# A change to a kernel

A Trainium2 kernel in raw Bass. Each change is traced through the code before it is run; then its result is given, and at the end why.

## The inputs

From the reference program:

~~~python
D_MODEL = 1024
BATCH = 1
SEQ = 256
DEPTH = 2
GRID_W = 64
NA_HEADS = 8
NA_HEAD_DIM = 64
NA_WIDTH = NA_HEADS * NA_HEAD_DIM
NA_ROWS = 8
NA_COLS = 16
Q_BLOCK_COLS = 16
KEY_BAND_COLS = Q_BLOCK_COLS + NA_COLS
N_COL_BLOCKS = GRID_W // Q_BLOCK_COLS
F_GROUPS = 4
F_GROUP_DIM = 128
F_WIDTH = F_GROUPS * F_GROUP_DIM
IN_COLS = 3 * NA_WIDTH + F_WIDTH + 2 * D_MODEL
D_FF = 2816
RMS_EPS = 1e-6
HEAD_DIM = 64
ROT_DIM = HEAD_DIM // 4
ROPE_THETA = 500000.0
NORM_EPS = 1e-6
Q_BLOCK = 128
SB_HEADS = 4
NSA_HEADS = 8
NSA_GROUPS = 2
NSA_HPG = NSA_HEADS // NSA_GROUPS
NSA_CMP_LEN = 32
NSA_CMP_STRIDE = 16
NSA_CMP_HIDDEN = 2 * HEAD_DIM
NSA_SEL_LEN = 64
NSA_SEL_N = 16
NSA_WINDOW = 512
NSA_FORCED_SCORE = 1.0e4
DSA_HEADS = 4
DSA_IDX_HEADS = 8
DSA_IDX_DIM = 32
DSA_IDX_ROT = DSA_IDX_DIM // 4
DSA_TOPK = 256
SB_W = SB_HEADS * HEAD_DIM
NSA_QW = NSA_HEADS * HEAD_DIM
NSA_KVW = NSA_GROUPS * HEAD_DIM
DSA_QW = DSA_HEADS * HEAD_DIM
D_IN = sum(IN_WIDTHS)
def setup_inputs(seed=0):
    out = dict(first_inputs(seed))
    for name, value in second_inputs(seed + 1).items():
        if name != "x":
            out[name + "_2"] = value
    return out
def setup_inputs(seed=0):
    import zlib
    import numpy as np
    out = dict(_drawn_inputs(seed))
    spreads = {}
    factors = {'ffn1_norm_2': 3.031,
     'nsa_q_norm_2': 8.0,
     'nsa_k_norm_2': 8.0,
     'dsa_q_norm_2': 8.0,
     'dsa_k_norm_2': 8.0,
     'ffn2_norm_2': 4.496}
    for name, (base, spread) in spreads.items():
        noise = np.random.default_rng([zlib.crc32(name.encode()), seed]).standard_normal(out[name].shape)
        drawn = base * np.exp(spread * noise) if base else spread * noise
        out[name] = jnp.asarray(drawn.astype(out[name].dtype))
    for name, factor in factors.items():
        out[name] = (out[name] * factor).astype(out[name].dtype)
    return out
~~~

## The kernel

This version passes the check below. Parts that the changes do not touch are left out, as marked.

~~~python
from contextlib import ExitStack
import numpy as np
from concourse import mybir
F32 = mybir.dt.float32
F32R = mybir.dt.float32r
ACT = mybir.ActivationFunctionType
ALU = mybir.AluOpType
AX = mybir.AxisListType
P = 128
D = 1024
KD = D // P
T = 256
TT = T // P
DFF = 2816
FC = DFF // P
LAYERS = 2
HALF = 512
CH = 1024
SLOT = 3 * CH
EPS = 1e-6
MASKED = -1.0e30
NA_HEADS, DH = 8, 64
NA_W = NA_HEADS * DH
F_GROUPS, F_DIM = 4, 128
GRID_W, NA_ROWS, NA_COLS = 64, 8, 16
SCALE = DH ** -0.5
PAIRS = NA_HEADS // 2
MIX1_SLOTS = 16
SB_HEADS, NSA_HEADS, NSA_GROUPS, DSA_HEADS = 4, 8, 2, 4
IDX_HEADS, IDX_DIM, TOPK = 8, 32, 64
CMP_LEN, CMP_STRIDE = 32, 16
NCMP = T // CMP_STRIDE - CMP_LEN // CMP_STRIDE + 1
CB = 16
MIX2_SLOTS = 22
class Stream:
    def __init__(self, nc, sb, sem, dram):
        self.nc, self.dram = nc, dram
        self.raw = [sb("w_raw_front", [P, 2, 2 * CH], F32), sb("w_raw_back", [P, 2, CH], F32)]
        self.hi = [sb("w_hi_front", [P, 2, 2 * CH], F32R), sb("w_hi_back", [P, 2, CH], F32R)]
        self.lo = [sb("w_lo_front", [P, 2, 2 * CH], F32R), sb("w_lo_back", [P, 2, CH], F32R)]
        self.loaded = [[sem(f"w_{part}_loaded{i}") for i in range(2)] for part in ("front", "back")]
        self.hi_done = [sem("w_front_hi"), sem("w_back_hi")]
        self.split = [sem("w_front_split"), sem("w_back_split")]
        self.used = [sem("w_front_used"), sem("w_back_used")]
    def load(self, sp, part, slot, parity):
        sp.wait_ge(self.split[part], slot + 1)
        at = slice(0, 2 * CH) if part == 0 else slice(2 * CH, SLOT)
        sp.dma_start(self.raw[part][:, parity], self.dram[slot][:, at]).then_inc(
            self.loaded[part][parity], 16)
    def load_slots(self, sp, first, count):
        with sp.Fori(0, count // 2) as i:
            for k in range(2):
                self.load(sp, 0, first + 2 * i + k + 1, 1 - k)
                self.load(sp, 1, first + 2 * i + k, k)
    def round_hi(self, act, part, base, slot):
        parity = slot % 2
        act.wait_ge(self.loaded[part][parity], 8 * (base + slot - parity) + 16)
        act.wait_ge(self.used[part], (base + slot) * (2 - part) + 2 - part)
        self.nc.scalar.copy(self.hi[part][:, parity], self.raw[part][:, parity]).then_inc(
            self.hi_done[part], 1)
    def feed(self, act, base, slot):
        self.round_hi(act, 0, base, slot + 1)
        self.round_hi(act, 1, base, slot)
    def rest(self, eng, part, slot, parity):
        eng.wait_ge(self.hi_done[part], slot + 1)
        eng.wait_ge(self.split[part], slot + 2)
        eng.tensor_tensor(
            self.lo[part][:, parity], self.raw[part][:, parity],
            self.hi[part][:, parity].bitcast(F32), ALU.subtract).then_inc(self.split[part], 1)
    def rest_half(self, eng, slot, parity, c, done):
        eng.wait_ge(self.hi_done[0], slot + 1)
        eng.wait_ge(self.split[0], slot + 2)
        at = slice(c * CH, (c + 1) * CH)
        eng.tensor_tensor(
            self.lo[0][:, parity, at], self.raw[0][:, parity, at],
            self.hi[0][:, parity, at].bitcast(F32), ALU.subtract).then_inc(done, 1)
    def split_pair(self, dve, base, slot):
        self.rest(dve, 0, base + slot + 1, (slot + 1) % 2)
        self.rest(dve, 1, base + slot, slot % 2)
    def chunk(self, pe, base, slot, c):
        part = c // 2
        if c != 1:
            pe.wait_ge(self.split[part], base + slot + 3)
        return self.parts(slot, c)
    def parts(self, slot, c):
        part = c // 2
        at = slice((c % 2) * CH, (c % 2) * CH + CH)
        return self.hi[part][:, slot % 2, at], self.lo[part][:, slot % 2, at]
    def taken(self, last, c):
        last.then_inc(self.used[c // 2], 1)
    def wait_taken(self, eng, base, slot, c):
        if c == 2:
            eng.wait_ge(self.used[1], base + slot + 3)
        else:
            eng.wait_ge(self.used[0], (base + slot) * 2 + 4 + c + 1)
class State:
    pass
class Marks:
    def __init__(self, sem, prefix, totals):
        self.sem = {name: sem(prefix + name) for name in totals}
        self.totals = totals
        self.made = {name: 0 for name in totals}
    def inc(self, instruction, name):
        self.made[name] += 1
        instruction.then_inc(self.sem[name], 1)
    def need(self, eng, layer, name, k):
        eng.wait_ge(self.sem[name], layer * self.totals[name] + k)
    def after(self, eng, name):
        eng.wait_ge(self.sem[name], self.made[name])
    def check(self):
        assert all(self.made[n] == LAYERS * self.totals[n] for n in self.totals), {
            n: (self.made[n], self.totals[n]) for n in self.totals
            if self.made[n] != LAYERS * self.totals[n]}
def product(nc, out, a, b, start, stop):
    (ah, al), (bh, bl) = a, b
    nc.tensor.matmul(out, ah, bl, start=start, stop=False)
    nc.tensor.matmul(out, al, bh, start=False, stop=False)
    return nc.tensor.matmul(out, ah, bh, start=False, stop=stop)
def shared_state(nc, sb, ps, sem):
# ... lines 120 to 129 left out
    with ExitStack() as own:
        s.xlh = own.enter_context(nc.sbuf_tensor("xt_lo_hi", [P, KD, 2, T], F32R))
# ... lines 132 to 139 left out
    with ExitStack() as own:
        s.hh = own.enter_context(nc.sbuf_tensor("hidden_hi", [P, 2, T], F32R))
        s.hl = own.enter_context(nc.sbuf_tensor("hidden_lo", [P, 2, T], F32R))
# ... lines 143 to 145 left out
    s.py = [ps(f"ps_y{i}", [P, HALF], F32) for i in range(4)]
# ... lines 147 to 170 left out
SUMS = ((0, 1), (1, 2), (2, 4), (4, 6), (6, 8))
SUM_OF = (0, 1, 2, 2, 3, 3, 4, 4)
NS = len(SUMS)
def y_region(s, c0, c1):
    at = (c0 % 2) * T
    return s.py[c0 // 2][:, at:at + (c1 - c0) * T]
def fetch_table(s, n, func, k):
    s.nc.scalar.wait_ge(s.table_in, 2 * n + k + 1)
    s.nc.scalar.activation(s.scrap[:, 0:1], s.scrap[:, 1:2], func).then_inc(s.table_in, 1)
def squares(s, n, p):
    s.nc.scalar.wait_ge(s.x_ready, NS * n + SUM_OF[2 * p + 1] + 1)
    s.nc.scalar.activation(s.squares[:, p], s.x[:, 2 * p:2 * p + 2].rearrange("p k t -> p (k t)"),
                           ACT.Square).then_inc(s.sq_ready, 1)
def root(s, n):
    nc, act = s.nc, s.nc.scalar
    act.wait_ge(s.ms_done, n + 1)
    nc.scalar.activation(s.rms[:], s.py[0][:, 0:TT], ACT.Sqrt, bias=s.eps[:, 0:1],
                         scale=1.0 / D).then_inc(s.rms_ready, 1)
    act.wait_ge(s.rcol_ready, n + 1)
    for i in range(TT):
        last = nc.scalar.activation(s.diag[:, i * P:(i + 1) * P], s.ident[:], ACT.Copy,
                                    scale=s.rcol[:, i:i + 1])
    last.then_inc(s.diag_ready, 1)
def lead_scalar(s, w, base, slot0, n):
    nc, act = s.nc, s.nc.scalar
    g = s.gains[n]
    fetch_table(s, n, ACT.Sqrt, 1)
    w.feed(act, base, slot0)
    for k in range(KD):
        act.wait_ge(s.x_ready, NS * n + SUM_OF[k] + 1)
        nc.scalar.activation(s.xh[:, k], s.x[:, k], ACT.Copy,
                             scale=g[:, k:k + 1]).then_inc(s.xh_ready, 1)
        if k % 2 == 1:
            squares(s, n, k // 2)
def residual(s, w, n, j, came):
    base, slot, c, factor = came
    c0, c1 = SUMS[j]
    if c1 < KD:
        s.nc.vector.wait_ge(s.y_bank, 3 * (n - 1) + (c1 + 1) // 2)
    else:
        w.wait_taken(s.nc.vector, base, slot, c)
    xs = s.x[:, c0:c1].rearrange("p k t -> p (k t)")
    s.nc.vector.scalar_tensor_tensor(xs, y_region(s, c0, c1), factor, xs, ALU.mult,
                                     ALU.add).then_inc(s.x_ready, 1)
def enter(s, w, n, came):
    nc, dve = s.nc, s.nc.vector
    g = s.gains[n]
    def add(j):
        if came is not None:
            residual(s, w, n, j, came)
    def low(k):
        dve.wait_ge(s.xh_ready, KD * n + k + 1)
        nc.vector.scalar_tensor_tensor(s.xl[:, k], s.x[:, k], g[:, k:k + 1],
                                       s.xh[:, k].bitcast(F32), ALU.mult, ALU.subtract).then_inc(
            s.xl_ready, 1)
    add(0)
    add(1)
    low(0)
    add(2)
    low(1)
    add(3)
    low(2)
    low(3)
    add(4)
    for k in range(4, KD):
        low(k)
def add_squares(s, n):
    nc, dve = s.nc, s.nc.vector
    for p in range(1, KD // 2):
        dve.wait_ge(s.sq_ready, KD // 2 * n + p + 1)
        if p > 1:
            dve.wait_ge(s.sums_ready, 4 * n + p - 1)
        nc.vector.tensor_tensor(s.squares[:, 0], s.squares[:, 0], s.squares[:, p],
                                ALU.add).then_inc(s.sums_ready, 1)
    dve.wait_ge(s.sums_ready, 4 * n + 3)
    nc.vector.tensor_tensor(s.squares[:, 0, 0:T], s.squares[:, 0, 0:T], s.squares[:, 0, T:2 * T],
                            ALU.add).then_inc(s.sums_ready, 1)
def inverse(s, n):
    s.nc.vector.wait_ge(s.rms_ready, n + 1)
    s.nc.vector.reciprocal(s.rcol[:], s.rms[:]).then_inc(s.rcol_ready, 1)
def inverse_rows(s, n):
    s.nc.vector.wait_ge(s.rows_done, n + 1)
    s.nc.vector.tensor_copy(s.rbc[:], s.py[1][:, 0:T]).then_inc(s.rbc_ready, 1)
def mean_squares(s, n):
    nc, pe = s.nc, s.nc.tensor
    pe.wait_ge(s.sums_ready, 4 * n + 4)
    for i in range(TT):
        last = nc.tensor.matmul(s.py[0][:, i:i + 1], s.squares[:, 0, i * P:(i + 1) * P],
                                s.ones[:, 0:1])
    last.then_inc(s.ms_done, 1)
def spread_rows(s, n):
    s.nc.tensor.wait_ge(s.diag_ready, n + 1)
    s.nc.tensor.matmul(s.py[1][:, 0:T], s.ones[:], s.diag).then_inc(s.rows_done, 1)
def wait_x(s, n, k):
    s.nc.tensor.wait_ge(s.xl_ready, KD * n + k + 1)
def by_both(s, bank, part, k):
    nc = s.nc
    hi, lo = part
    cols = slice(k * P, (k + 1) * P)
    def by_hi():
        return nc.tensor.matmul(bank[:], hi[:, cols], s.xlh[:, k].rearrange("p j t -> p (j t)"),
                                start=k == 0, stop=k == KD - 1)
    if k == 0:
        by_hi()
    last = nc.tensor.matmul(bank[:, 0:T], lo[:, cols], s.xh[:, k], start=False, stop=False)
    if k > 0:
        last = by_hi()
    return last
def ffn_up(s, w, base, slot):
    for c in range(2):
        part = w.chunk(s.nc.tensor, base, slot, c)
        bank = (s.pj, s.pa)[c][slot % 2]
        for k in range(KD):
            last = by_both(s, bank, part, k)
        w.taken(last, c)
def ffn_first(s, w, base, slot0, n):
    pe = s.nc.tensor
    gate0, up0 = w.chunk(pe, base, slot0, 0), w.chunk(pe, base, slot0, 1)
    gate1, up1 = w.parts(slot0 + 1, 0), w.parts(slot0 + 1, 1)
    for k in range(KD):
        wait_x(s, n, k)
        last_gate = by_both(s, s.pj[0], gate0, k)
        last_up = by_both(s, s.pa[0], up0, k)
        if k == 0:
            pe.wait_ge(s.half_split, HALF_AT[n] + 1)
        last = by_both(s, s.pj[1], gate1, k)
        if k == KD - 1:
            w.taken(last_gate, 0)
            w.taken(last_up, 1)
            w.taken(last, 0)
        if k == KD - 3:
            mean_squares(s, n)
    spread_rows(s, n)
    pe.wait_ge(w.split[0], base + slot0 + 4)
    for k in range(KD):
        last = by_both(s, s.pa[1], up1, k)
    w.taken(last, 1)
def ffn_down(s, w, base, slot, h_count, start=False, stop=False):
    nc, pe = s.nc, s.nc.tensor
    hi, lo = w.chunk(pe, base, slot, 2)
    pe.wait_ge(s.h_ready, h_count)
    par = slot % 2
    for c in range(KD):
        cols = slice(c * P, (c + 1) * P)
        last = product(nc, y_region(s, c, c + 1), (hi[:, cols], lo[:, cols]),
                       (s.hh[:, par], s.hl[:, par]), start and c % 2 == 0,
                       stop and c % 2 == 1)
        if stop and c % 2 == 1 and c < KD - 1:
            last.then_inc(s.y_bank, 1)
    w.taken(last, 2)
def ffn_tensor(s, w, base, slot0, n, f):
    c0 = f * FC
    ffn_first(s, w, base, slot0, n)
    ffn_down(s, w, base, slot0, c0 + 1, start=True)
    with s.nc.tensor.Fori(1, FC // 2) as g:
        for k in range(2):
            ffn_up(s, w, base + 2 * g, slot0 + k)
            ffn_down(s, w, base + 2 * g, slot0 + k - 1, c0 + 2 * g + k)
    ffn_down(s, w, base, slot0 + FC - 1, c0 + FC, stop=True)
def ffn_scalar(s, w, base, slot0, n, f):
    nc, act = s.nc, s.nc.scalar
    c0 = f * FC
    def silu(before, slot):
        act.wait_ge(s.gate_scaled, c0 + before + slot - slot0 + 1)
        at = s.act[:, slot % 2]
        nc.scalar.activation(at, at, ACT.Silu).then_inc(s.silu_done, 1)
# ... lines 337 to 346 left out
def ffn_vector(s, w, base, slot0, n, f, came):
    nc, dve = s.nc, s.nc.vector
    c0 = f * FC
    def add_gate(before, k):
        w.wait_taken(dve, base + before, slot0 + k, 0)
        p = k % 2
        nc.vector.tensor_reduce(s.act[:, p], s.pj[p][:].rearrange("p (j t) -> p t j", j=2), AX.X,
                                ALU.add).then_inc(s.gate_added, 1)
    def scale_gate(before, k, rows):
        p = k % 2
        dve.wait_ge(s.gate_added, c0 + before + k + 1)
        nc.vector.tensor_tensor(s.act[:, p], s.act[:, p], rows, ALU.mult).then_inc(
            s.gate_scaled, 1)
    def add_up(before, k):
        w.wait_taken(dve, base + before, slot0 + k, 1)
        p = k % 2
        nc.vector.tensor_reduce(s.hid[:, p], s.pa[p][:].rearrange("p (j t) -> p t j", j=2), AX.X,
                                ALU.add).then_inc(s.up_added, 1)
    def scale_up(before, k, rows):
        p = k % 2
        dve.wait_ge(s.up_added, c0 + before + k + 1)
        nc.vector.tensor_tensor(s.hid[:, p], s.hid[:, p], rows, ALU.mult).then_inc(s.up_scaled, 1)
    def hidden(before, k):
        p, done = k % 2, c0 + before + k + 1
        dve.wait_ge(s.up_scaled, done)
        dve.wait_ge(s.silu_done, done)
        nc.vector.tensor_tensor(s.hid[:, p], s.act[:, p], s.hid[:, p],
                                ALU.mult).then_inc(s.hid_done, 1)
        dve.wait_ge(s.hid_done, done)
        nc.vector.tensor_copy(s.hh[:, p], s.hid[:, p]).then_inc(s.hh_done, 1)
        dve.wait_ge(s.hh_done, done)
        nc.vector.tensor_tensor(s.hl[:, p], s.hid[:, p], s.hh[:, p].bitcast(F32),
                                ALU.subtract).then_inc(s.h_ready, 1)
    def front(before, k):
        w.rest(nc.vector, 0, base + slot0 + before + k, k % 2)
    def back(before, k):
        w.rest(nc.vector, 1, base + slot0 + before + k, k % 2)
    def step(before, k):
        add_gate(before, k)
        scale_gate(before, k, s.rbc[:])
        back(before, k)
        add_up(before, k)
        scale_up(before, k, s.rbc[:])
        hidden(before, k)
    w.rest_half(nc.vector, base + slot0 + 1, 1, 0, s.half_split)
    enter(s, w, n, came)
    add_squares(s, n)
    w.rest_half(nc.vector, base + slot0 + 1, 1, 1, w.split[0])
    inverse(s, n)
    add_gate(0, 0)
    add_up(0, 0)
# ... lines 398 to 402 left out
    back(0, 0)
    dve.wait_ge(s.rbc_ready, n + 1)
    front(0, 2)
    step(0, 1)
    front(0, 3)
    with dve.Fori(0, FC // 2 - 2) as i:
        for k in (2, 3):
            step(2 * i, k)
            front(2 * i, k + 2)
    step(0, FC - 2)
    front(0, FC)
    step(0, FC - 1)
def finish(s, w, n, came):
    for j in range(NS):
        residual(s, w, n, j, came)
def normed_vector(s, mark, g, n):
    nc, dve = s.nc, s.nc.vector
    dve.wait_ge(s.rbc_ready, n + 1)
    def scale(p):
        if p >= 2:
            mark.after(dve, "xn_ready")
        for kk in range(2):
            k = 2 * p + kk
            last = nc.vector.scalar_tensor_tensor(s.scaled[p % 2][:, kk], s.x[:, k], g[:, k:k + 1],
                                                  s.rbc[:], ALU.mult, ALU.mult)
        mark.inc(last, "xn_raw")
    def low(p):
        dve.wait_ge(mark.sem["xn_hi"], mark.made["xn_ready"] + 1)
        mark.inc(nc.vector.tensor_tensor(s.nl[:, 2 * p:2 * p + 2], s.scaled[p % 2][:],
                                         s.nh[:, 2 * p:2 * p + 2].bitcast(F32), ALU.subtract),
                 "xn_ready")
    scale(0)
    scale(1)
    for p in range(KD // 2):
        low(p)
        if p + 2 < KD // 2:
            scale(p + 2)
def normed_scalar(s, mark, layer):
    for p in range(KD // 2):
        mark.need(s.nc.scalar, layer, "xn_raw", p + 1)
        mark.inc(s.nc.scalar.copy(s.nh[:, 2 * p:2 * p + 2], s.scaled[p % 2][:]), "xn_hi")
Q_V, Q_U, Q_Q, Q_K, Q_GATE, Q_Y, Q_O = 0, 4, 8, 12, 16, 32, 40
JOBS1 = PAIRS * TT
SPLIT_JOBS1 = (0, 2, 3, 5, 6)
MIX1_TOTALS = dict(
    v_ready=2, u_ready=2, q_ready=4, k_ready=4, dft1_done=4, dft1_ready=4, dft2_done=4,
    dft_hi=4, dft_ready=4, gate_ready=16, scores_done=JOBS1, biased=JOBS1, max_ready=JOBS1,
    exp_ready=2 * JOBS1, inv_sum=JOBS1, probs_ready=JOBS1, probsT_done=JOBS1,
    probsT_ready=JOBS1, pv_done=JOBS1, o_hi=JOBS1, o_ready=JOBS1, sigmoid_ready=16, gated=8,
    summed=8, m_hi=8, m_ready=8, xn_raw=4, xn_hi=4, xn_ready=4)
def mix1_state(sb, s):
    u = sb("m1_u", [P, TT, NA_W], F32)
    v = sb("m1_v", [P, TT, NA_W], F32)
    m = State()
# ... lines 457 to 467 left out
    m.gate = s.over
    m.bias = sb("m1_rel_bias", [P, TT, NA_HEADS, T], F32)
    m.sc = sb("m1_scores", [P, 2, 2, T], F32)
    m.pT = sb("m1_probsT", [P, 2, 4, P], F32)
    m.nmax = sb("m1_neg_max", [P, 2, 2], F32)
    m.sum = sb("m1_exp_sum", [P, 2, 2], F32)
    m.inv = sb("m1_inv_exp_sum", [P, 2, 2], F32)
    m.gy = u[:, :].rearrange("p b (j t) -> p b j t", j=2)
    m.m = v[:, 0].rearrange("p (b t) -> p b t", b=2)
    return m
def project(s, w, base, slot0, q, out, xn=None):
    hi, lo = w.chunk(s.nc.tensor, base, slot0 + q // 3, q % 3)
    for k in range(KD):
        if xn is not None and k % 2 == 0:
            mark, layer = xn
            mark.need(s.nc.tensor, layer, "xn_ready", k // 2 + 1)
        cols = slice(k * P, (k + 1) * P)
        last = product(s.nc, out, (hi[:, cols], lo[:, cols]), (s.nh[:, k], s.nl[:, k]),
                       k == 0, k == KD - 1)
    w.taken(last, q % 3)
def wide_part(s, w, base, slot0, q0, j, banks, xh, xl, n=None):
    q = q0 + j
    hi, lo = w.chunk(s.nc.tensor, base, slot0 + q // 3, q % 3)
    for kk in range(2):
        k, cols = 2 * j + kk, slice(kk * HALF, (kk + 1) * HALF)
        if n is not None:
            wait_x(s, n, k)
        for i in range(TT):
            toks = slice(i * P, (i + 1) * P)
            last = product(s.nc, banks[i][:], (xh[:, k, toks], xl[:, k, toks]),
                           (hi[:, cols], lo[:, cols]), k == 0, k == KD - 1)
    w.taken(last, q % 3)
def project_wide(s, w, base, slot0, q0, banks, xn=None):
    for j in range(KD // 2):
        if xn is not None:
            mark, layer = xn
            mark.need(s.nc.tensor, layer, "xn_ready", j + 1)
        wide_part(s, w, base, slot0, q0, j, banks, s.nh, s.nl)
O_ORDER = (0, 1, 2, 3, 5, 6, 4, 7)
def project_out(s, merged_hi, merged_lo, w, base, slot0, q0, mark, layer):
    pe = s.nc.tensor
    for k in O_ORDER:
        q = q0 + k
        hi, lo = w.chunk(pe, base, slot0 + q // 3, q % 3)
        mark.need(pe, layer, "m_ready", k + 1)
        for c in range(KD):
            cols = slice(c * P, (c + 1) * P)
            last = product(s.nc, y_region(s, c, c + 1), (hi[:, cols], lo[:, cols]),
                           (merged_hi[:, k], merged_lo[:, k]), k == 0 and c % 2 == 0,
                           k == KD - 1 and c % 2 == 1)
            if k == KD - 1 and c % 2 == 1 and c < KD - 1:
                last.then_inc(s.y_bank, 1)
        w.taken(last, q % 3)
def mix1_tensor(s, m, mark, w, base, slot0, n, layer):
    nc, pe = s.nc, s.nc.tensor
    def need(name, k):
        mark.need(pe, layer, name, k)
    for j in range(KD // 2):
        wide_part(s, w, base, slot0, Q_V, j, s.pj, s.xh, s.xl, n)
    for j in range(KD // 2):
        wide_part(s, w, base, slot0, Q_U, j, s.py[2:4], s.xh, s.xl)
        if j == 0:
            mean_squares(s, n)
        if j == 1:
            spread_rows(s, n)
    need("v_ready", 2)
    for j in range(8):
        if j >= 6:
            need("k_ready", j - 5)
        elif j >= 2:
            need("q_ready", j - 1)
        project(s, w, base, slot0, Q_Q + j, s.pj[j % 2][:, 0:T],
                (mark, layer) if j == 0 else None)
    need("u_ready", 2)
    pe.wait_ge(s.consts_loaded, 16 * CONSTS1)
    for g in range(F_GROUPS):
        if g >= 2:
            need("dft1_ready", g - 1)
        for i in range(TT):
# ... lines 547 to 549 left out
    for g in range(F_GROUPS):
        need("dft1_ready", min(g + 3, F_GROUPS))
        if g >= 2:
            need("dft_ready", g - 1)
        out = s.pa[g % 2][:, 0:T]
        nc.tensor.matmul(out, m.dft_c[:, 0], m.a[:, g, 0:T], start=True, stop=False)
        mark.inc(nc.tensor.matmul(out, m.dft_c[:, 1], m.a[:, g, T:2 * T], start=False, stop=True),
                 "dft2_done")
    need("q_ready", 4)
    for job in range(JOBS1 + 1):
        if job < JOBS1:
            pair, i = divmod(job, TT)
            if job == 0:
                need("v_ready", 2)
                need("k_ready", 4)
            if job >= 2:
                need("biased", job - 1)
            mark.inc(nc.tensor.matmul(s.py[job % 2][:], m.qT[:, pair, i * P:(i + 1) * P],
                                      m.kbd[:, pair].rearrange("p e t -> p (e t)")), "scores_done")
            if job >= 1:
                need("gate_ready", 2 * job - 1)
            project(s, w, base, slot0, Q_GATE + 2 * job, s.pj[0][:, 0:T])
        if job >= 1:
# ... lines 573 to 576 left out
            for e in range(2):
                for kc in range(TT):
                    last = nc.tensor.transpose(s.py[2 + b][:, (e * 2 + kc) * P:(e * 2 + kc + 1) * P],
                                               m.sc[:, b, e, kc * P:(kc + 1) * P], s.ident[:])
            mark.inc(last, "probsT_done")
        if job < JOBS1:
# ... lines 583 to 585 left out
        if job >= 1:
            pair = (job - 1) // TT
            need("probsT_ready", job)
            if job >= 3:
# ... lines 590 to 592 left out
            for e in range(2):
                head = 2 * pair + e
                for kc in range(TT):
                    last = nc.tensor.matmul(s.pa[b][e * DH:(e + 1) * DH, 0:P],
# ... lines 597 to 599 left out
    for c in range(KD):
# ... lines 601 to 606 left out
        for j, h_, l_ in ((1, m.fh, m.fl), (0, m.oh, m.ol)):
            for k in range(PAIRS):
                if c == 0 and j == 0:
                    need("o_ready", TT * (k + 1))
                cols = slice((j * PAIRS + k) * P, (j * PAIRS + k + 1) * P)
                last = product(nc, s.pj[c % 2][:, j * T:(j + 1) * T], (hi[:, cols], lo[:, cols]),
                               (h_[:, k], l_[:, k]), k == 0, k == PAIRS - 1)
        w.taken(last, q % 3)
    project_out(s, s.nh, s.nl, w, base, slot0, Q_O, mark, layer)
def mix1_scalar(s, m, mark, w, base, slot0, n, layer):
    nc, act = s.nc, s.nc.scalar
    def need(name, k):
        mark.need(act, layer, name, k)
    def feed(q):
        if q % 3 == 2 and q // 3 + 1 < MIX1_SLOTS:
            w.feed(act, base, slot0 + q // 3 + 1)
    lead_scalar(s, w, base, slot0, n)
    w.feed(act, base, slot0 + 1)
    w.round_hi(act, 1, base, slot0 + 2)
    root(s, n)
    w.wait_taken(act, base, slot0 + (Q_V + 3) // 3, (Q_V + 3) % 3)
    for i in range(TT):
        mark.inc(nc.scalar.activation(m.v[:, i], s.pj[i][:], ACT.Copy, scale=s.rcol[:, i:i + 1]),
                 "v_ready")
    w.round_hi(act, 0, base, slot0 + 3)
    normed_scalar(s, mark, layer)
    fetch_table(s, n, ACT.Exp, 2)
    w.wait_taken(act, base, slot0 + (Q_U + 3) // 3, (Q_U + 3) % 3)
    for i in range(TT):
        mark.inc(nc.scalar.activation(m.u[:, i], s.py[2 + i][:], ACT.Copy,
                                      scale=s.rcol[:, i:i + 1]), "u_ready")
    for q in range(Q_Q, Q_K):
        feed(q)
    for j in range(PAIRS):
        q = Q_K + j
        feed(q)
        w.wait_taken(act, base, slot0 + q // 3, q % 3)
        for e in range(2):
            rows = slice(e * DH, (e + 1) * DH)
            last = nc.scalar.copy(m.kbd[rows, j, e], s.pj[j % 2][rows, 0:T])
        mark.inc(last, "k_ready")
# ... lines 648 to 650 left out
    def gate(idx):
        q = Q_GATE + idx
        feed(q)
        w.wait_taken(act, base, slot0 + q // 3, q % 3)
        mark.inc(nc.scalar.copy(m.gate[:, idx // 2, idx % 2], s.pj[idx % 2][:, 0:T]), "gate_ready")
    def sigmoid(c):
        for j in range(2):
            need("gate_ready", 2 * c + j + 1)
            col = 3 * KD + j * KD + c
            mark.inc(nc.scalar.activation(m.gate[:, c, j], m.gate[:, c, j], ACT.Sigmoid,
                                          bias=s.par1_all[:, layer, col:col + 1]),
                     "sigmoid_ready")
    for job in range(JOBS1 + 1):
# ... lines 664 to 670 left out
        if job < JOBS1:
            gate(2 * job + 1)
            need("max_ready", job + 1)
            b = job % 2
            for e in range(2):
                mark.inc(nc.scalar.activation(m.sc[:, b, e], m.sc[:, b, e], ACT.Exp,
                                              bias=m.nmax[:, b, e:e + 1],
                                              accum_out=m.sum[:, b, e:e + 1]), "exp_ready")
        if job == JOBS1 - 1:
# ... lines 680 to 687 left out
        feed(q)
def mix1_vector(s, m, mark, w, base, slot0, n, layer):
    nc, dve = s.nc, s.nc.vector
    def need(name, k):
        mark.need(dve, layer, name, k)
    def split(slot):
        w.split_pair(nc.vector, base, slot0 + slot)
    enter(s, w, n, (base, slot0 - 1, 2, 0.5))
    w.rest(nc.vector, 1, base + slot0, 0)
    w.rest(nc.vector, 0, base + slot0 + 1, 1)
    add_squares(s, n)
    w.rest(nc.vector, 1, base + slot0 + 1, 1)
    inverse(s, n)
    w.rest(nc.vector, 0, base + slot0 + 2, 0)
    inverse_rows(s, n)
    normed_vector(s, mark, s.gains[n], n)
    w.rest(nc.vector, 1, base + slot0 + 2, 0)
    w.rest(nc.vector, 0, base + slot0 + 3, 1)
    for j in range(PAIRS):
        q = Q_Q + j
        w.wait_taken(dve, base, slot0 + q // 3, q % 3)
        mark.inc(nc.vector.tensor_copy(m.qT[:, j], s.pj[j % 2][:, 0:T]), "q_ready")
        if j % 3 == 0:
            split(3 + j // 3)
    split(5)
    for g in range(F_GROUPS):
        need("dft2_done", g + 1)
        mark.inc(nc.vector.tensor_copy(m.fh[:, g], s.pa[g % 2][:, 0:T]), "dft_hi")
        need("dft_hi", g + 1)
        mark.inc(nc.vector.tensor_tensor(m.fl[:, g], s.pa[g % 2][:, 0:T],
                                         m.fh[:, g].bitcast(F32), ALU.subtract), "dft_ready")
    dve.wait_ge(s.bias_loaded, 16 * layer + 16)
    for job in range(JOBS1 + 2):
        b = job % 2
        if job < JOBS1:
            pair, i = divmod(job, TT)
            need("scores_done", job + 1)
            if job >= 2:
                need("probsT_done", job - 1)
            scores = m.sc[:, b].rearrange("p e t -> p (e t)")
            mark.inc(nc.vector.scalar_tensor_tensor(
                scores, s.py[b][:], SCALE,
                m.bias[:, i, 2 * pair:2 * pair + 2].rearrange("p e t -> p (e t)"),
                ALU.mult, ALU.add), "biased")
            need("biased", job + 1)
            mark.inc(nc.vector.tensor_reduce(m.nmax[:, b], m.sc[:, b], AX.X, ALU.max, negate=True),
                     "max_ready")
            if job in SPLIT_JOBS1:
                split(6 + SPLIT_JOBS1.index(job))
        if job >= 2:
            done, i = job - 1, (job - 2) % TT
            need("pv_done", done)
            toks = slice(i * P, (i + 1) * P)
            oh, ol = m.oh[:, (job - 2) // TT, toks], m.ol[:, (job - 2) // TT, toks]
            mark.inc(nc.vector.tensor_copy(oh, s.pa[b][:, 0:P]), "o_hi")
            need("o_hi", done)
            mark.inc(nc.vector.tensor_tensor(ol, s.pa[b][:, 0:P], oh.bitcast(F32), ALU.subtract),
                     "o_ready")
        if job < JOBS1:
            need("exp_ready", 2 * job + 2)
            mark.inc(nc.vector.reciprocal(m.inv[:, b], m.sum[:, b]), "inv_sum")
            need("inv_sum", job + 1)
            for e in range(2):
                last = nc.vector.tensor_scalar(m.sc[:, b, e], m.sc[:, b, e], m.inv[:, b, e:e + 1],
                                               None, ALU.mult)
            mark.inc(last, "probs_ready")
    merge_vector(s, m, mark, w, base, slot0, Q_Y, layer)
# ... lines 755 to 772 left out
def move_on(eng, sem, count, by):
    eng.wait_ge(sem, count)
    eng.sem_inc(sem, by)
def final_norm_scalar(s, n):
    fetch_table(s, n, ACT.Sqrt, 1)
    for p in range(KD // 2):
        squares(s, n, p)
    root(s, n)
    move_on(s.nc.scalar, s.table_in, 2 * n + 3, 1)
    move_on(s.nc.scalar, s.xh_ready, KD * n, KD)
def final_norm_vector(s, n):
    nc, dve = s.nc, s.nc.vector
    add_squares(s, n)
    inverse(s, n)
    inverse_rows(s, n)
    dve.wait_ge(s.rbc_ready, n + 1)
    for c0, c1 in SUMS:
        for k in range(c0, c1):
            last = nc.vector.scalar_tensor_tensor(s.x[:, k], s.x[:, k], s.fgain[:, k:k + 1],
                                                  s.rbc[:], ALU.mult, ALU.mult)
        last.then_inc(s.x_ready, 1)
    move_on(dve, s.xl_ready, KD * n, KD)
def final_norm_tensor(s, n):
    mean_squares(s, n)
    spread_rows(s, n)
    move_on(s.nc.tensor, s.y_bank, 3 * n, 3)
GATES = 3 * KD
# ... lines 800 to 803 left out
NG = NSA_HEADS + DSA_HEADS + 2 * NSA_GROUPS + 1
NORM_W = NG * DH
ZN_W = NORM_W + NSA_GROUPS * DH
ZI_IK, ZI_IW, ZI_GATE, ZI_NVS, ZI_DV = 256, 288, 296, 320, 448
KD_AT = (NSA_HEADS + DSA_HEADS) * DH
NKV = 2 * NSA_GROUPS + 1
SBW = T + P
REPLACED = -3.0e38
NSA_JOBS = [(p, i, br) for p in range(NSA_HEADS // 2) for i in range(TT) for br in (1, 2)]
DSA_JOBS = [(p, i, 3) for p in range(DSA_HEADS // 2) for i in range(TT)]
JOBS = NSA_JOBS + DSA_JOBS
GROUPS = [(p, i) for p in range((NSA_HEADS + DSA_HEADS) // 2) for i in range(TT)]
def job_group(job):
    p, i, br = JOBS[job]
    return (p + (NSA_HEADS // 2 if br == 3 else 0)) * TT + i
LAST_JOB = {g: max(j for j in range(len(JOBS)) if job_group(j) == g) for g in range(len(GROUPS))}
GATE_AT = dict(zip((1, 2, 3, 5, 6, 7, 9, 10, 11, 13, 14, 15, 16, 17, 18, 19), range(8, GATES)))
GATES_IN_SORT = 20
SPLIT_STEPS = [step for step, g in GATE_AT.items() if P2_GATE[g] % 3 == 2]
# ... lines 823 to 843 left out
    sc = sb("m2_scores", [P, 2, HALF], F32)
# ... lines 845 to 851 left out
    m.sc = sc
# ... lines 853 to 890 left out
    m.nmax = sb("m2_neg_max", [P, 2, 2], F32)
# ... lines 892 to 905 left out
def mix2_tensor(s, m, mark, w, base, slot0, n, layer):
    nc, pe = s.nc, s.nc.tensor
    def need(name, k):
        mark.need(pe, layer, name, k)
    def gate(g):
        if g < 2:
            need("dm_ready", 3 + g)
        else:
            need("gate_ready", g - 1)
        project(s, w, base, slot0, P2_GATE[g], s.pj[g % 2][:, 0:T])
    def sb_z(h, last):
        rows, bank = slice((h % 2) * DH, (h % 2 + 1) * DH), s.pj[h % 2]
        nc.tensor.matmul(bank[:, 0:T], m.sk[rows, h // 2, 0:P], m.sq[rows, h // 2], start=True,
                         stop=False)
        return nc.tensor.matmul(bank[:, T:SBW], m.sk[rows, h // 2, P:T], m.sq[rows, h // 2, P:T],
                                start=False, stop=last)
    def sb_scores(h):
        if h < 2:
            need("sk_ready", 2)
        else:
            need("dm_ready", h - 1)
        mark.inc(sb_z(h, True), "z_done")
    def sb_tails(h):
        sp, bank = m.sc[:, h % 2], s.pj[h % 2]
        need("sp_ready", h + 1)
        sb_z(h, False)
        nc.tensor.matmul(bank[:, 0:T], m.tri[:, 0], sp[:, 0:T], start=False, stop=False)
        nc.tensor.matmul(bank[:, P:T], m.tri[:, 1], sp[:, T:SBW], start=False, stop=False)
        mark.inc(nc.tensor.matmul(bank[:, T:SBW], m.tri[:, 0], sp[:, T:SBW], start=False,
                                  stop=True), "d_done")
    def sb_out(pair):
        for h in (2 * pair, 2 * pair + 1):
            need("w_ready", h + 1)
            rows, cols = slice((h % 2) * DH, (h % 2 + 1) * DH), slice(h * DH, (h + 1) * DH)
            nc.tensor.matmul(s.pa[pair][rows, 0:T], m.zv[:, 0, cols], m.sw[:, h % 2, 0:T],
                             start=True, stop=False)
            last = nc.tensor.matmul(s.pa[pair][rows, P:T], m.zv[:, 1, cols], m.sw[:, h % 2, T:SBW],
                                    start=False, stop=True)
        mark.inc(last, "osb_done")
    def raw_part(part, k, out):
        hi, lo = part
        cols = slice(k * P, (k + 1) * P)
        return product(nc, out[:, 0:T], (hi[:, cols], lo[:, cols]), (s.xh[:, k], s.xl[:, k]),
                       k == 0, k == KD - 1)
    q0, q1 = w.chunk(pe, base, slot0, 0), w.chunk(pe, base, slot0, 1)
    k1 = w.parts(slot0 + 1, 0)
    for k in range(KD):
        wait_x(s, n, k)
        last_q0 = raw_part(q0, k, s.pj[0])
        last_q1 = raw_part(q1, k, s.pj[1])
        if k == 0:
            pe.wait_ge(s.half_split, HALF_AT[n] + 1)
        last_k1 = raw_part(k1, k, s.pa[1])
        if k == KD - 1:
            w.taken(last_q0, 0)
            w.taken(last_q1, 1)
            w.taken(last_k1, 0)
        if k == KD - 3:
            mean_squares(s, n)
    spread_rows(s, n)
    k0 = w.chunk(pe, base, slot0, 2)
    for k in range(KD):
        last = raw_part(k0, k, s.pa[0])
    w.taken(last, 2)
    pe.wait_ge(s.zeroed, 1)
    pe.wait_ge(w.split[0], base + slot0 + 4)
    pe.wait_ge(s.rbc_ready, n + 1)
    for j in range(KD // 2):
        wide_part(s, w, base, slot0, P2_WIDE, j, s.py, s.xh, s.xl)
    for h in (0, 1):
        sb_scores(h)
    project_wide(s, w, base, slot0, P2_WIDE + 4, s.py[2:4], (mark, layer))
    for h in (0, 1):
        sb_tails(h)
    need("wide_ready", 2)
    project_wide(s, w, base, slot0, P2_WIDE + 8, s.py[0:2])
    sb_out(0)
    for h in (2, 3):
        sb_scores(h)
# ... lines 985 to 1031 left out
        last = nc.tensor.transpose(s.pa[0][:, a * 2 * CB:(a + 1) * 2 * CB],
                                   m.hidt[:, a * P:(a + 1) * P], s.ident[0:2 * CB, 0:2 * CB])
# ... lines 1034 to 1049 left out
        last = nc.tensor.transpose(s.py[1][:, i * P:(i + 1) * P],
                                   m.ikdup[:, i].rearrange("p e d -> p (e d)"), s.ident[:])
# ... lines 1052 to 1099 left out
        last = nc.tensor.transpose(s.pa[1][:, i * P:(i + 1) * P],
                                   m.cs[:, i].rearrange("p h c -> p (h c)"), s.ident[:])
# ... lines 1102 to 1165 left out
def mix2_scalar(s, m, mark, w, base, slot0, n, layer):
    nc, act = s.nc, s.nc.scalar
    fed = [6]
    def need(name, k):
        mark.need(act, layer, name, k)
    def chunk(q, wait=True):
        while fed[0] <= q:
            if fed[0] % 3 == 2 and fed[0] // 3 + 1 < MIX2_SLOTS:
                w.feed(act, base, slot0 + fed[0] // 3 + 1)
            fed[0] += 1
        if wait:
            w.wait_taken(act, base, slot0 + q // 3, q % 3)
    def gate(g):
        chunk(P2_GATE[g])
        mark.inc(nc.scalar.copy(m.gate[g][:, 0:T], s.pj[g % 2][:, 0:T]), "gate_ready")
    def wide(b, dests):
        chunk(P2_WIDE + (4 * b + 3 if b < 4 else 17))
        for i in range(TT):
            bank = s.py[2 * (b % 2) + i]
            if b == 0:
                mark.inc(nc.scalar.activation(dests[i], bank[:], ACT.Copy,
                                              scale=s.rcol[:, i:i + 1]), "wide_ready")
            else:
                mark.inc(nc.scalar.copy(dests[i], bank[:, 0:dests[i].shape[-1]]), "wide_ready")
        chunk(P2_WIDE + 4 * b + 4 if b < 4 else P2_G0, False)
    def sb_softplus(h):
        for k in (h, h + 1):
            need("abs_ready", k + 1)
            a = m.sw[:, k % 2, 0:SBW]
            mark.inc(nc.scalar.activation(a, a, ACT.Exp, scale=-1.0), "e_ready")
        for k in (h, h + 1):
            need("e_ready", k + 1)
            a = m.sw[:, k % 2, 0:SBW]
            mark.inc(nc.scalar.activation(a, a, ACT.Ln, bias=1.0), "l_ready")
    def sb_weights(h):
        for k in (h, h + 1):
            need("dm_ready", k + 1)
            a = m.sw[:, k % 2, 0:SBW]
            mark.inc(nc.scalar.activation(a, a, ACT.Exp), "w_ready")
# ... lines 1205 to 1247 left out
        last = nc.scalar.copy(m.ikbd[rows, e], s.py[1][rows, 0:T])
# ... lines 1249 to 1277 left out
    def sigmoids(c):
        for g in range(3 * c, 3 * c + 3):
            at = m.gate[g][:, 0:T]
            need("gate_ready", g + 1)
            mark.inc(nc.scalar.activation(at, at, ACT.Sigmoid), "sigmoid_ready")
    for step in range(len(JOBS) + 1):
# ... lines 1284 to 1289 left out
        if step < len(JOBS):
            b, kw = step % 2, (JOBS[step][1] + 1) * P
            need("max_ready", step + 1)
            for e in range(2):
                at = m.sc[:, b, e * kw:(e + 1) * kw]
                mark.inc(nc.scalar.activation(at, at, ACT.Exp, bias=m.nmax[:, b, e:e + 1],
                                              accum_out=m.sum[:, b, e:e + 1]), "exp_ready")
        if step == len(JOBS) - 1:
# ... lines 1298 to 1307 left out
        mark.inc(nc.scalar.copy(s.nh[:, c], m.m[:, c % 2]), "m_hi")
    chunk(P2_O + KD - 1, False)
def mix2_vector(s, m, mark, w, base, slot0, n, layer):
    nc, dve = s.nc, s.nc.vector
    def need(name, k):
        mark.need(dve, layer, name, k)
    def step(ins):
        mark.inc(ins, "vec_step")
        mark.after(dve, "vec_step")
    def after(name):
        mark.after(dve, name)
    def split(slot):
        w.split_pair(nc.vector, base, slot0 + slot)
    w.rest_half(nc.vector, base + slot0 + 1, 1, 0, s.half_split)
    enter(s, w, n, (base, slot0 - 1, 2, 0.5))
    w.rest(nc.vector, 1, base + slot0, 0)
    add_squares(s, n)
    w.rest_half(nc.vector, base + slot0 + 1, 1, 1, w.split[0])
    inverse(s, n)
    inverse_rows(s, n)
    dve.wait_ge(s.rbc_ready, n + 1)
    for j in range(2):
        w.wait_taken(dve, base, slot0, j)
        mark.inc(nc.vector.scalar_tensor_tensor(m.sq[:, j], s.pj[j][:, 0:T], SCALE, s.rbc[:],
                                                ALU.mult, ALU.mult), "sq_ready")
    w.rest(nc.vector, 1, base + slot0 + 1, 1)
    for j, slot, c in ((1, 1, 0), (0, 0, 2)):
        w.wait_taken(dve, base, slot0 + slot, c)
        mark.inc(nc.vector.tensor_tensor(m.sk[:, j], s.pa[j][:, 0:T], s.rbc[:], ALU.mult),
                 "sk_ready")
    w.rest(nc.vector, 0, base + slot0 + 2, 0)
    normed_vector(s, mark, s.gains[n], n)
    w.rest(nc.vector, 1, base + slot0 + 2, 0)
    w.rest(nc.vector, 0, base + slot0 + 3, 1)
    dve.wait_ge(s.consts2_loaded, 16 * CONSTS2)
    for pair in range(2):
        for h in (2 * pair, 2 * pair + 1):
            z, a = m.sc[:, h % 2, 0:SBW], m.sw[:, h % 2, 0:SBW]
            need("z_done", h + 1)
            if h >= 2:
# ... lines 1348 to 1351 left out
            after("zm_ready")
            mark.inc(nc.vector.scalar_tensor_tensor(a, z, -1.0, z, ALU.mult, ALU.max), "abs_ready")
        split(3 + 3 * pair)
        for h in (2 * pair, 2 * pair + 1):
            z, a = m.sc[:, h % 2, 0:SBW], m.sw[:, h % 2, 0:SBW]
            need("l_ready", h + 1)
            mark.inc(nc.vector.scalar_tensor_tensor(z, z, 0.0, a, ALU.max, ALU.add), "sp_ready")
        split(4 + 3 * pair)
        for h in (2 * pair, 2 * pair + 1):
            need("d_done", h + 1)
            mark.inc(nc.vector.tensor_tensor(m.sw[:, h % 2, 0:SBW], s.pj[h % 2][:, 0:SBW],
                                             m.sbmask[:], ALU.add), "dm_ready")
        if pair == 0:
            split(5)
        need("osb_done", pair + 1)
        mark.inc(nc.vector.tensor_copy(m.oh[:, pair], s.pa[pair][:, 0:T]), "osb_hi")
        after("osb_hi")
        mark.inc(nc.vector.tensor_tensor(m.ol[:, pair], s.pa[pair][:, 0:T],
                                         m.oh[:, pair].bitcast(F32), ALU.subtract), "osb_ready")
    need("xg_done", 1)
    dve.wait_ge(s.par2_loaded, 16 * layer + 16)
# ... lines 1373 to 1404 left out
    def table(r, k, half):
        return r[:, :, k].rearrange("p i (g f) -> p i g f", g=1)
# ... lines 1407 to 1425 left out
        last = nc.vector.tensor_tensor(m.zn[:, i, 0:NORM_W], m.zn[:, i, 0:NORM_W],
                                       m.par[:, 0:NORM_W], ALU.mult)
# ... lines 1428 to 1434 left out
        last = nc.vector.tensor_copy(m.kdup[:, i], keys.to_broadcast([P, NKV, 2, DH]))
# ... lines 1436 to 1461 left out
        last = nc.vector.tensor_copy(m.kcbd[rows, :, e],
                                     s.pa[1][rows, 0:2 * CB].rearrange("p (g c) -> p g c", c=CB))
# ... lines 1464 to 1466 left out
        last = nc.vector.scalar_tensor_tensor(
            m.cs[:, i], s.pa[0][:, i * P:(i + 1) * P].rearrange("p (h c) -> p h c", c=CB), SCALE,
            m.cmask[:, i].rearrange("p (h c) -> p h c", h=1).to_broadcast([P, NSA_HEADS, CB]),
            ALU.mult, ALU.add)
    step(last)
    flat = m.cs[:].rearrange("p i h c -> p (i h) c")
    def over_keys(x):
        return x.rearrange("p (n c) -> p n c", c=1).to_broadcast([P, TT * NSA_HEADS, CB])
# ... lines 1475 to 1502 left out
    def ordered():
        dve.sem_inc(s.order, 1)
# ... lines 1505 to 1585 left out
PAR = 3 * KD
# ... lines 1587 to 1590 left out
HALF_AT = {n: k for k, n in enumerate(
    [n for n in range(X2 - 1) if n % 3 != 1] + [X2 + n for n in range(3 * LAYERS)])}
def build(nc, a):
    with ExitStack() as ctx:
        def sb(name, shape, dt):
            return ctx.enter_context(nc.sbuf_tensor(name, shape, dt))
        def ps(name, shape, dt):
            return ctx.enter_context(nc.psum_tensor(name, shape, dt))
        def sem(name):
            return ctx.enter_context(nc.semaphore(name))
# ... lines 1601 to 1605 left out
        s.gains = {n: (s.par1_all if n < X2 else s.par2_all)[
            :, n // 3 if n < X2 else (n - X2) // 3, n % 3 * KD:(n % 3 + 1) * KD] if n < X2 - 1
            else None if n == X2 - 1
            else s.par2_all[:, (n - X2) // 3, (n - X2) % 3 * KD:((n - X2) % 3 + 1) * KD]
            for n in range(X2 + 3 * LAYERS)}
# ... lines 1611 to 1618 left out
        with ExitStack() as own:
            m1 = mix1_state(lambda name, shape, dt: own.enter_context(nc.sbuf_tensor(name, shape, dt)), s)
        with ExitStack() as own:
            m2 = mix2_state(lambda name, shape, dt: own.enter_context(nc.sbuf_tensor(name, shape, dt)), s)
# ... lines 1623 to 1631 left out
        def _(sp):
            w.load(sp, 0, 0, 0)
            for layer in range(LAYERS):
                base = layer * SLOTS1
                w.load_slots(sp, base, FC)
                sp.wait_ge(s.x_ready, NS * (3 * layer + 1))
                sp.dma_start(m1.bias[:], a["rel_bias"][layer]).then_inc(s.bias_loaded, 16)
                w.load_slots(sp, base + FC, MIX1_SLOTS + FC)
            w.load_slots(sp, SLOTS2_AT, FC)
# ... lines 1641 to 1729 left out
def columns(mat):
    rows, cols = mat.shape
    return [mat[:, c * P:(c + 1) * P].reshape(rows // P, P, P).transpose(1, 0, 2).reshape(P, rows)
            for c in range(cols // P)]
def wide(mat):
    return [mat[2 * j * P:(2 * j + 2) * P].reshape(2, P, HALF).transpose(1, 0, 2).reshape(P, CH)
            for j in range(KD // 2)]
def row_chunks(mat):
    return [mat[k * P:(k + 1) * P] for k in range(mat.shape[0] // P)]
def ffn_chunks(w_in, w_out):
    gate, up, down = columns(w_in[:, :DFF]), columns(w_in[:, DFF:]), row_chunks(w_out)
    return [x for three in zip(gate, up, down) for x in three]
def side_by_side(a, b):
    return [np.concatenate(two, axis=1) for two in zip(a, b)]
def mix1_chunks(w_in, na_out, f_out, w_o):
    q, k, v, u, ga, gf = np.split(w_in, [512, 1024, 1536, 2048, 3072], axis=1)
    gates = [x for two in zip(columns(ga), columns(gf)) for x in two]
    return (wide(v) + wide(u) + columns(q) + columns(k) + gates
            + side_by_side(columns(na_out), columns(f_out)) + row_chunks(w_o))
def per_partition(vec):
    return vec.reshape(KD, P).T
def relative_bias(rpb):
    t = np.arange(T)
    r, c = t // GRID_W, t % GRID_W
    start = np.clip(c - NA_COLS // 2, 0, GRID_W - NA_COLS)
    inside = (c[None, :] >= start[:, None]) & (c[None, :] < start[:, None] + NA_COLS)
    dr = r[None, :] - r[:, None] + NA_ROWS - 1
    dc = np.clip(c[None, :] - c[:, None], 1 - NA_COLS, NA_COLS - 1) + NA_COLS - 1
    out = np.where(inside[None], rpb[:, dr, dc], np.float32(MASKED))
    return out.reshape(NA_HEADS, TT, P, T).transpose(2, 1, 0, 3)
def dft_constants():
    t = np.arange(T)
    ang_t = 2 * np.pi * ((t[:, None] * t[None, :]) % T) / T
    time = np.concatenate([np.cos(ang_t), np.sin(ang_t)], axis=1).reshape(TT, P, 2 * T)
    c = np.arange(F_DIM)
    ang_c = 2 * np.pi * ((c[:, None] * c[None, :]) % F_DIM) / F_DIM
    chan = np.stack([np.cos(ang_c), -np.sin(ang_c)], axis=1) / np.sqrt(T * F_DIM)
    return time.transpose(1, 0, 2).astype(np.float32), chan.astype(np.float32)
# ... lines 1768 to 1771 left out
    def cat(*parts):
        return np.concatenate(parts, axis=1)
    rest = cat(dk, nvw)
    width = rest.shape[1]
    rest = rest.reshape(2, 4, P, width).transpose(0, 2, 1, 3).reshape(2, P, 4 * width)
# ... lines 1777 to 1784 left out
def mixer_params(q_norm, k_norm, dsa_q, dsa_k, w2, pe):
    gains = np.concatenate([q_norm] * NSA_HEADS + [dsa_q] * DSA_HEADS + [k_norm[1]] * NSA_GROUPS
                           + [k_norm[2]] * NSA_GROUPS + [dsa_k, k_norm[0]])
    pos = pe.reshape(2, CMP_LEN // 2, P).transpose(2, 0, 1).reshape(P, CMP_LEN)
    return np.concatenate([np.tile(gains, (P, 1)), w2[0], w2[1], pos], axis=1)
def rope_table(pos, rot):
    inv = np.float32(500000.0) ** (-np.arange(0, rot, 2, dtype=np.float32) / np.float32(rot))
    ang = pos.astype(np.float32)[:, None] * inv[None, :]
    return np.stack([np.cos(ang), np.sin(ang)], axis=1)
def block2_constants():
    t, p = np.arange(T), np.arange(P)
    off = np.float32(MASKED)
    def tiles(x):
        return x.reshape((TT, P) + x.shape[1:]).swapaxes(0, 1)
    def mask(ok):
        return np.where(ok, np.float32(0), off)
    ends = np.arange(CB) * CMP_STRIDE + CMP_LEN - 1
    sb = mask(t[:, None] < t[None, :])
    return dict(
# ... lines 1804 to 1809 left out
        ropec=np.tile(rope_table(ends, DH // 4), (NSA_GROUPS, 1, 1)))
def kernel(**inputs):
# ... lines 1812 to 1846 left out
    aps = {k[3:]: nc.dram_tensor(k, v.shape, F32, kind="ExternalInput").ap()
           for k, v in arrays.items()}
    aps["out"] = nc.dram_tensor("out", (P, KD, T), F32, kind="ExternalOutput").ap()
# ... lines 1850 to 1853 left out
~~~

## The check

Each version is built for the chip and then run in the instruction-level simulator with its race detector on. The run must end, and the outputs must be finite and agree with the reference within bounds. A version can fail by a data race, a semaphore race, a deadlock, NaN or inf, wrong values, a read of memory that it has not written, or a refusal by the build. The simulator fills memory that was never written with NaN and refuses most reads of bytes that still belong to an earlier tile. The race detector takes semaphore waits and drains, with what follows from them, as order. Queue order serves between TensorE's matmuls and transposes, except in the row-tile case below; on another engine it does not order a compute instruction's write after an earlier compute instruction's read, whatever the distance. It also counts as data races, when nothing orders them, two engines on one PSUM bank and 32-partition quadrant, reads included; two matmuls from different row tiles of one tiling mode into one bank and quadrant; and two Pool instructions in which different Q7 cores both read or both write the same 16 partitions, the cores being counted from each operand's start partition. A wait on an engine's compute instruction covers its earlier compute instructions. Most reads of SBUF or PSUM bytes last written under another tensor's name are refused, padding included.

## Change 1, to the kernel above

~~~diff
--- before.py
+++ after.py
@@ -725,13 +725,14 @@
             if job >= 2:
                 need("probsT_done", job - 1)
             scores = m.sc[:, b].rearrange("p e t -> p (e t)")
-            mark.inc(nc.vector.scalar_tensor_tensor(
-                scores, s.py[b][:], SCALE,
-                m.bias[:, i, 2 * pair:2 * pair + 2].rearrange("p e t -> p (e t)"),
-                ALU.mult, ALU.add), "biased")
+            for e in range(2):
+                last = nc.vector.tensor_tensor_reduce(
+                    m.sc[:, b, e], s.py[b][:, e * T:(e + 1) * T], m.bias[:, i, 2 * pair + e], -SCALE, 3.0e38,
+                    ALU.add, ALU.min, m.nmax[:, b, e:e + 1])
+            mark.inc(last, "biased")
             need("biased", job + 1)
-            mark.inc(nc.vector.tensor_reduce(m.nmax[:, b], m.sc[:, b], AX.X, ALU.max, negate=True),
-                     "max_ready")
+            dve.sem_inc(mark.sem["max_ready"], 1)
+            mark.made["max_ready"] += 1
             if job in SPLIT_JOBS1:
                 split(6 + SPLIT_JOBS1.index(job))
         if job >= 2:
~~~

### Trace

**Step 1. The diff, in order.**
- Removed: one `scalar_tensor_tensor` per job. It wrote `m.sc[:, b]` ([P, 512]) from PSUM `s.py[b]` times `SCALE` plus `m.bias`, incrementing `biased`.
- Added: for `e` in 0, 1, a `tensor_tensor_reduce` on 256 columns. It reads `s.py[b][:, e*T:(e+1)*T]` and `m.bias[:, i, 2*pair+e]`, with `-SCALE`, `3.0e38`, `ALU.add`, `ALU.min`. It writes `m.sc[:, b, e]` and, as accumulator output, `m.nmax[:, b, e:e+1]`. The second increments `biased`.
- Removed: the `tensor_reduce` with `ALU.max, negate=True` that wrote `m.nmax[:, b]` and incremented `max_ready`.
- Added: `dve.sem_inc(mark.sem["max_ready"], 1)` and a manual `mark.made["max_ready"] += 1`.

**Step 2. Shapes and operands of the new instruction.** `m.sc` is [P, 2, 2, T], so `m.sc[:, b, e]` is [P, 256]. `s.py[b]` is [P, 512], and the slices 0:256 and 256:512 stay in its one 2 KiB bank. `m.bias` is [P, TT, 8, T]. At job 0 (pair 0, i 0) heads 0 and 1 are read; at job 3 (pair 1, i 1) heads 2 and 3; at job 7 (pair 3, i 1) heads 6 and 7. These are the heads of the removed slice `2 * pair:2 * pair + 2`.

One tensor input is in PSUM and one in SBUF. The Trainium skill's page on PSUM allows VectorE at most one tensor input from PSUM, so this is within the rule. All operands are fp32 and start at partition 0. The constant 3.0e38 is below the fp32 maximum. The Trainium skill does not give this call's argument order. A build refusal remains a small possibility, with no printed line pointing to one.

**Step 3. Counts of `biased` and `max_ready`.** Does each job still add exactly one? `mark.inc(last, "biased")` stands after the `e` loop: one per job, 8 per layer, 16 over two layers. The `sem_inc` adds one per job as well, and `made` is raised by hand, so `Marks.check` gets 16 against `LAYERS * JOBS1`. The scalar wait `need("max_ready", job + 1)` in layer 1, job 0 asks for 8 + 1 = 9, which the ninth increment meets. No deadlock follows.

**Step 4. Is the sequencer's increment early?** The `sem_inc` is not attached to an engine instruction. The PSUM page of the Trainium skill warns that a trailing sequencer increment can fire while engine work is still in flight. Here `need("biased", job + 1)` stands directly before it. That wait is for the completion increment of the `e = 1` instruction, and the check states that a wait on an engine's compute instruction covers its earlier compute instructions, so `e = 0` is covered too. Both halves of `m.sc` and both columns of `m.nmax` are written before `max_ready` rises. The suspicion closes on that `need`.

**Step 5. The two reduces back to back.** They write disjoint columns: `m.sc[:, b, 0]` and `m.sc[:, b, 1]`, `nmax` column 0 and column 1. Neither reads what the other writes. The accumulator state belongs to each instruction's own accumulator read, so no shared SBUF operand lies between them.

**Step 6. Reuse of buffers.** At job 2, b = 0 again.
- `m.nmax[:, 0]` was last read by the two Exp instructions of job 0. VectorE passed `need("exp_ready", 2 * job + 2)` at job 0, value 2, before job 1 began.
- `m.sc[:, 0]` was read by the transposes of job 0. `need("probsT_done", job - 1)` asks for 1 at job 2, ahead of the new writes.
- `s.py[0]` is rewritten by the score matmul of job 2 only after `need("biased", job - 1)`, value 1. That increment comes from the second half and covers the first.
- At job 7, b = 1, the same waits ask for `probsT_done` 6 on VectorE and `biased` 6 on TensorE.

All are met in order, so no race appears in the changed accesses.

**Step 7. What values land in `m.sc`?** Before, the value was s = SCALE * py + bias. With `ALU.add` combining the tensors and `-SCALE` multiplying the result, it is now -SCALE * (py + bias), SCALE = 0.125. Two things differ: the sign, and the bias now scaled by 0.125. Does the host or ScalarE compensate?

`relative_bias` is untouched and returns `rpb` entries or `MASKED` = -1.0e30, with no division by SCALE or negation. The printed consumer is
`nc.scalar.activation(m.sc[:, b, e], m.sc[:, b, e], ACT.Exp, bias=m.nmax[:, b, e:e + 1], accum_out=m.sum[:, b, e:e + 1])`.
It has no `scale=` argument, so the exponent is `m.sc + m.nmax`. A negated score needs a scale of -1 there. Block 2's `sb_softplus` writes `scale=-1.0` explicitly for its own negation; this line does not.

**Step 8. The row of job 0 by numbers.** `inside` admits 16 of every 64 grid columns, so for T = 256 each query has 4 * 16 = 64 keys inside and 192 masked. For a masked key, py + (-1e30) is -1e30 in fp32, and times -0.125 gives +1.25e29. For inside keys the result is an ordinary number.

`ALU.min` starting at 3.0e38 picks the smallest, -0.125 * max(py + bias) over inside keys, a moderate number. That is the right sign for a negative maximum and would serve an Exp that negates its input. The Exp as printed computes exp(1.25e29 + moderate) on 192 columns of each row: +inf in fp32. `accum_out` sums to +inf in `m.sum`.

**Step 9. Downstream.** `nc.vector.reciprocal(m.inv[:, b], m.sum[:, b])` gives 0 from +inf. The following `tensor_scalar` multiplies `m.sc` by `m.inv`: inf * 0 is NaN on the masked columns. The transposes and PV matmuls then carry NaN into the attention output, and the residual stream takes it on. This happens at job 0, layer 0, for every row and every schedule.

**Step 10. Does the finding hang on the scaling order?** Suppose `-SCALE` multiplied only `py` before the add. Then masked entries would be -1e30, and `min` would give `nmax` near -1e30. Every exponent would be hugely negative, every exponential 0, the sum 0, its reciprocal inf, and 0 * inf NaN. Both readings end with a non-finite value.

**Step 11. Omitted lines.** Parts of `mix1_scalar`, `mix1_state` and `kernel` are left out, but the Exp line, `relative_bias` and the `m.bias` load are printed in full and the single hunk does not touch them.

**Step 12. Weighing.** Ordering, counts and buffer reuse hold. The certain fault is the negated score, with the mask at +1.25e29, fed to an Exp without negation. Overflow to inf at the first softmax job, then NaN, comes before any comparison of values. A refusal of the new call by the builder is the main alternative. The forecast is a failure by NaN or inf.

Verdict before the run: it produces NaN or inf (chance of passing: 3 in 100).

### Result

The version produced NaN or inf.

~~~text
NonfiniteError: dt.float32@m1_scores_set:[[1024, 128], [1, 256]]_acted has 24576 nonfinite elements, 75%
~~~

## Trying a fix

Steps 7 and 8 found it: `m1_scores_set` holds `m.sc` after Exp, and 24576 of 128 * 256 elements, 75%, are the 192 masked keys per row. The Exp needs `scale=-1.0`; `relative_bias` must supply bias divided by `SCALE`, since `-SCALE` multiplies the sum.

~~~diff
--- before.py
+++ after.py
@@ -674,5 +674,5 @@
             b = job % 2
             for e in range(2):
-                mark.inc(nc.scalar.activation(m.sc[:, b, e], m.sc[:, b, e], ACT.Exp,
+                mark.inc(nc.scalar.activation(m.sc[:, b, e], m.sc[:, b, e], ACT.Exp, scale=-1.0,
                                               bias=m.nmax[:, b, e:e + 1],
                                               accum_out=m.sum[:, b, e:e + 1]), "exp_ready")
@@ -1758,5 +1758,5 @@
     dc = np.clip(c[None, :] - c[:, None], 1 - NA_COLS, NA_COLS - 1) + NA_COLS - 1
     out = np.where(inside[None], rpb[:, dr, dc], np.float32(MASKED))
-    return out.reshape(NA_HEADS, TT, P, T).transpose(2, 1, 0, 3)
+    return (out / np.float32(SCALE)).reshape(NA_HEADS, TT, P, T).transpose(2, 1, 0, 3)
 def dft_constants():
     t = np.arange(T)
~~~

The Exp then computes exp(SCALE * py + bias - max). Division by 0.125 is exact, masks become -8e30 and their stored scores 1e30, so masked exponentials are 0 and each row's sum is at least about 1. No count, wait or buffer size changes. The finite 25% suggests that `nmax` already holds the minimum. What remains is a fault in later accesses that the early NaN check hid, which the trace's waits make unlikely. Chance of passing: 91 in 100.

The patched version passed the check.

The run confirms that the two patched lines together cure the fault and keep the fused reduce; neither line was tried alone, and the patched version was not run on a chip. By the arithmetic, `scale=-1.0` alone removes the reported inf, since masked keys at +1.25e29 then give 0; the division mends a second fault, the wrong weight of the bias, which no message showed. No wait is added and no overlap given up. The division reaches `m.bias` through left-out lines of `kernel`, which the pass bears out. Block 2's printed Exp reads scores that the change leaves alone, so it needs no such mend.

## Why change 1 failed

The deciding rule comes from the code's arithmetic: the Exp computes `m.sc + m.nmax` with no `scale=`, so `m.sc` must hold the positive score and `m.nmax` the negated row maximum. Before the change, `scalar_tensor_tensor` stored positive scores with the bias unscaled, and only the later `tensor_reduce` negated, through `negate=True`.

A chip (not run) would be harmed too: the ScalarE page gives `func(scale * in + bias)`, so masked keys would get the largest exponents whatever value the table saturates to.

The trace in hindsight. The forecast was right, and for the real cause. Steps 7 and 8 decided it, and they hold.

The first result settles step 10's doubt over the order of scaling. Had `-SCALE` multiplied `py` alone, the Exp output would have been 0 and the first non-finite value would have been in `m.inv`. It also closes step 2's doubt about refusal, since the build accepted the call.

Step 9's NaN downstream was not reached; the run stopped at the Exp. Step 11 leaned on the left-out part of `kernel` that fills `rel_bias`. The patched version's pass supports that, and it bears out steps 3 to 6 on counts, order and reuse, which the failing run had ended too early to test in full.

To carry over. When a fused instruction replaces the producer of softmax scores, work a masked element through sign and scale into the unchanged Exp, and check that its `scale` matches the sign now stored. A reduced maximum of the right sign does not show that the scores have it. Check too whether the new scale also multiplies the bias.
